# A change to a kernel

A Trainium2 kernel in Tile for eight cores. Each change is traced through the code before it is run; then its result is given, and at the end why.

## The inputs

From the reference program:

~~~python
D_MODEL = 1024
BATCH = 1
SEQ = 1024
DEPTH = 1
A_WIDTH = 256
A_GROUPS = 4
A_GDIM = A_WIDTH // A_GROUPS
CHUNK = 128
B_WIDTH = 256
POOL_WINDOWS = (2, 4, 8, 16)
B_GROUPS = len(POOL_WINDOWS)
B_GDIM = B_WIDTH // B_GROUPS
C_HEADS = 4
C_HEAD_DIM = 64
C_VDIM = 2 * C_HEAD_DIM
C_QK_WIDTH = C_HEADS * 2 * C_HEAD_DIM
C_V_WIDTH = C_HEADS * C_VDIM
Q_BLOCK = 128
N_BUCKETS = 32
MAX_EXACT = 16
MAX_DISTANCE = 128
IN_COLS = 2 * A_WIDTH + B_WIDTH + 2 * C_QK_WIDTH + C_V_WIDTH
N_BRANCH = 3
D_FF = 2816
CONV_WIDTH = 3
EPS = 1e-6
kernel_name = 'hybrid_gated_parallel_block'
_drawn_inputs = setup_float32
def setup_float32(seed: int = 0) -> dict:
    key = jax.random.key(0)
    ks = jax.random.split(key, 24)
    L, D = DEPTH, D_MODEL
    def nrm(k, shape, scale):
        return jax.random.normal(k, shape, jnp.float32) * scale
    def gain(k, shape):
        return 1.0 + nrm(k, shape, 0.05)
    return {
        'x': nrm(ks[0], (BATCH, SEQ, D), 1.0),
        'attn_norm_g': gain(ks[1], (L, D)),
        'w_in': nrm(ks[2], (L, D, IN_COLS), D ** -0.5),
        'w_gate': nrm(ks[3], (L, D, N_BRANCH * D), D ** -0.5),
        'b_gate': nrm(ks[4], (L, N_BRANCH * D), 0.01),
        'sgu_ln_g': gain(ks[5], (L, A_WIDTH)),
        'sgu_ln_b': nrm(ks[6], (L, A_WIDTH), 0.01),
        'sgu_w': nrm(ks[7], (L, A_GROUPS, CHUNK, CHUNK), CHUNK ** -0.5),
        'sgu_b': gain(ks[8], (L, A_GROUPS, CHUNK)),
        'proj_a': nrm(ks[9], (L, A_WIDTH, D), A_WIDTH ** -0.5),
        'pool_w': nrm(ks[10], (L, B_GROUPS, B_GDIM, B_GDIM), B_GDIM ** -0.5),
        'pool_scale': gain(ks[11], (L, B_WIDTH)),
        'proj_b': nrm(ks[12], (L, B_WIDTH, D), B_WIDTH ** -0.5),
        'diff_lam': nrm(ks[13], (L, 4, C_HEAD_DIM), 0.1),
        'diff_subln_g': gain(ks[14], (L, C_VDIM)),
        'proj_c': nrm(ks[15], (L, C_V_WIDTH, D), C_V_WIDTH ** -0.5),
        'w_out': nrm(ks[16], (L, D, D), D ** -0.5),
        'ffn_norm_g': gain(ks[17], (L, D)),
        'w_up': nrm(ks[18], (L, D, 2 * D_FF), D ** -0.5),
        'conv_w': nrm(ks[19], (L, CONV_WIDTH, D_FF), CONV_WIDTH ** -0.5),
        'conv_b': nrm(ks[20], (L, D_FF), 0.01),
        'w_down': nrm(ks[21], (L, D_FF, D), D_FF ** -0.5),
        'rel_bias': nrm(ks[22], (N_BUCKETS, C_HEADS), 0.5),
        'final_norm_g': gain(ks[23], (D,)),
    }
def setup_float32(seed=0):
    import zlib
    import numpy as np
    out = dict(_drawn_inputs(seed))
    spreads = {}
    factors = {'b_gate': 8.0,
     'sgu_ln_g': 4.987,
     'sgu_ln_b': 59.285,
     'sgu_b': 3.891,
     'pool_scale': 2.778,
     'diff_lam': 8.0,
     'diff_subln_g': 2.968,
     'conv_b': 24.651,
     'ffn_norm_g': 3.481}
    for name, (base, spread) in spreads.items():
        noise = np.random.default_rng([zlib.crc32(name.encode()), seed]).standard_normal(out[name].shape)
        drawn = base * np.exp(spread * noise) if base else spread * noise
        out[name] = jnp.asarray(drawn.astype(out[name].dtype))
    for name, factor in factors.items():
        out[name] = (out[name] * factor).astype(out[name].dtype)
    return out
def setup_inputs():
    return {k: jnp.asarray(v).astype(jnp.bfloat16) for k, v in setup_float32(0).items()}
~~~

## The kernel

This version passes the check below. Parts that the changes do not touch are left out, as marked.

~~~python
import math
import ml_dtypes
import numpy as np
import concourse.bass as bass
from concourse import mybir
from concourse.kernels.custom_comms.operand import DstId, remote_transfer
from concourse.libnrt import PhysicalAddress, logical_to_physical_core_id
from concourse.replica_groups import get_dma_mask_from_physical
BF = mybir.dt.bfloat16
F32 = mybir.dt.float32
ACT = mybir.ActivationFunctionType
ALU = mybir.AluOpType
AX = mybir.AxisListType
GROUP = [list(range(8))]
NBF = ml_dtypes.bfloat16
NEG = -1e30
def input_shard_spec():
    return {
        "x": (None, ("core_a", "core_b", "hbm"), None),
        "rel_bias": (None, ("core_a", "core_b")),
        "w_down": (None, "hbm", None),
        "conv_w": (None, None, "hbm"),
        "conv_b": (None, "hbm"),
    }
def _bucket(r):
    n = max(r, 0)
    if n < 16:
        return n
    v = 16 + int(np.float32(np.log(np.float32(n) / np.float32(16))) / np.float32(math.log(8.0)) * np.float32(16))
    return min(v, 31)
def _consts():
    cb = np.zeros((128, 448), np.float32)
# ... lines 33 to 36 left out
    for r in range(128):
        cb[r, 384 + r % 64] = 1.0
    oh = np.zeros((2, 33, 512), np.float32)
    for j in range(2):
        for side in range(2):
            for b in range(2):
                delta = 0 if side == 0 else 64 * (2 * j - 1)
                for n in range(127):
                    r = 128 * (1 - b) + delta + 63 - n
                    col = (side * 2 + b) * 128 + n
                    if r < 0:
                        oh[j, 32, col] = 1.0
                    else:
                        oh[j, _bucket(r), col] += 1.0
                        oh[j, 31, col] -= 1.0
    pc = np.zeros((8, 128, 40), np.float32)
    wins = (2, 4, 8, 16)
    for c in range(8):
        for p in range(128):
            for blk in range(2):
                w = wins[2 * blk + p // 64]
                for t in range(16):
                    pc[c, p, blk * 16 + t] = w / min(t + 1, w) if c == 0 else 1.0
                pc[c, p, 37 + blk] = 1.0 / w
            pc[c, p, 32] = 0.0 if c == 0 else 1.0
            odd = c % 2 == 1
            pc[c, p, 33] = 1.0 if odd else 0.0
            pc[c, p, 34] = 1.0 if (not odd and c > 0) else 0.0
            pc[c, p, 35] = 1.0 if (odd and c > 1) else 0.0
            pc[c, p, 36] = 0.0 if odd else 1.0
            pc[c, p, 39] = 0.125
    return cb.astype(NBF), oh.astype(NBF), pc
def _peer(arm, r):
    return logical_to_physical_core_id(arm.logical - arm.logical % 8 + r, arm.node_id_4)
def _mask(arm, a, b):
    return get_dma_mask_from_physical(_peer(arm, a), _peer(arm, b))
def _bits(m):
    return bin(m).count("1")
def kernel(tc, ins, outs):
    nc = tc.nc
    out = outs[0]
    V, S, G, T = nc.vector, nc.scalar, nc.gpsimd, nc.tensor
# ... lines 79 to 82 left out
    pid = nc.partition_id()
    def send(cc, arm, r, dst_rank, src, dst):
        me = arm.logical % 8
        pa = PhysicalAddress.from_phys(_peer(arm, dst_rank))
        m = _mask(arm, me, dst_rank)
        return remote_transfer(dst_ids=[DstId(rid=pa.rid, pnc=pa.pnc)], dma_engine_mask=m, remote_sem=r.sem, src=src, dst=dst)
    def a2a(dst, src):
        with tc.collective(replica_groups=GROUP, shared_outs=[dst[:]], sems=1, alternate_barrier_sems=True) as cc:
            (r,) = cc.sems
            inc = cc.remote_dma_broadcast_einops(dst[:], src[:], remote_sem=r, rearrange="R p S f -> S p R f")
            cc.wait_inc(r, inc, acquire=[dst[:]])
    def pair(dst, src):
        with tc.collective(replica_groups=GROUP, shared_outs=[dst[:]], sems=1, alternate_barrier_sems=True) as cc:
            (r,) = cc.sems
            for arm in tc.SwitchCoreId([mybir.EngineType.Pool], n=128):
                me = arm.logical % 8
                cc.remote_dma_fused([send(cc, arm, r, me ^ 1, src[:], dst[:])])
                n = _bits(_mask(arm, me, me ^ 1))
            cc.wait_inc(r, n, acquire=[dst[:]])
    loads = []
    def after(i, *deps):
        for d in deps:
            tc.add_manual_dep(
                i.ins,
                d.ins.name,
                mybir.DependencyInfo(mybir.DependencyClass.Sync, mybir.DependencyReason.DATA),
                reason="load pacing",
            )
    def order(i, dep):
        tc.add_manual_dep(
            i.ins,
            dep.ins.name,
            mybir.DependencyInfo(mybir.DependencyClass.NoSync, mybir.DependencyReason.SCHED_ONLY),
            reason="queue order",
        )
    last_small = [None]
    def chained(dst, src, dep=None):
        i = nc.sync.dma_start(dst, src)
        if dep is not None:
            after(i, dep)
        if last_small[0] is not None:
            order(i, last_small[0])
        last_small[0] = i
    def load(dst, src, gate=2, dep=None):
        i = nc.sync.dma_start(dst, src)
        if dep is not None:
            after(i, dep)
        if len(loads) >= gate:
            after(i, loads[-gate])
        loads.append(i)
        return i
    with (
        tc.sbuf_pool(name="wt", bufs=1) as wt,
        tc.sbuf_pool(name="sb", bufs=1) as sb,
        tc.sbuf_pool(name="sb2", bufs=2) as sb2,
        tc.tile_pool(name="dr", bufs=1, space=bass.MemoryType.DRAM) as dr,
    ):
        x_sb = sb.tile([128, 1024], BF, name="x_sb")
        cb = sb.tile([128, 448], BF, name="cb")
        prA = sb.tile([8, 128], BF, name="prA")
        prB = sb.tile([72, 128], BF, name="prB")
        pc = sb.tile([128, 40], F32, name="pc")
        nc.sync.dma_start(x_sb[:], ins["x"][0])
        nc.sync.dma_start(cb[:], cb_d[:])
        nc.sync.dma_start(prA[:], ins["attn_norm_g"].rearrange("o (k p) -> (o k) p", p=128))
        ident = cb[:, 0:128]
        jmat = cb[0:64, 128:256]
        tri = cb[:, 256:384]
        e2 = cb[:, 384:448]
        mhalf = sb.tile([128, 8], F32, name="mhalf")
        warm = sb.tile([128, 1], F32, name="warm")
        ones = sb.tile([1, 128], BF, name="ones")
        V.memset(mhalf[:], -0.5)
        V.memset(warm[:], 1.0)
        V.memset(ones[:], 1.0)
        dummy = sb.tile([128, 512], BF, name="dummy")
        V.memset(dummy[:], 1.0)
        G.tensor_tensor(warm[:], warm[:], mhalf[:, 0:1], op=ALU.pow)
        warm2 = sb.tile([128, 1], F32, name="warm2")
        S.activation(warm2[:], mhalf[:, 0:1], ACT.Gelu)
        wab = [wt.tile([128, 4, 768], BF, name=f"wab{i}") for i in range(2)]
        w_in = ins["w_in"][0].rearrange("(k p) n -> p k n", p=128)
        for i in range(2):
            nc.sync.dma_start(wab[i][:], w_in[:, 4 * i : 4 * i + 4, 0:768])
        wqkv = wt.tile([128, 3, 8, 128], BF, name="wqkv")
        head = pid // 2
        def load_qkv(i, **kw):
            load(wqkv[:, i, :, :], w_in[:, :, bass.ds(head * 128 + (768 + 512 * i), 128)], **kw)
        sguw = sb.tile([128, 4, 128], BF, name="sguw")
        lng = sb.tile([128, 256], BF, name="lng")
        lnb = sb.tile([128, 256], BF, name="lnb")
        bs = sb.tile([1, 512], BF, name="bs")
        nc.gpsimd.dma_start(bs[:], ins["sgu_b"].rearrange("o g t -> o (g t)"))
        relb = sb.tile([33, 1], BF, name="relb")
        V.memset(relb[:], NEG)
        nc.gpsimd.dma_start(relb[0:32, :], ins["rel_bias"][:, :])
        oh = sb.tile([33, 512], BF, name="oh")
        nc.sync.dma_start(oh[:], oh_d[bass.ds(pid % 2, 1), :, :].rearrange("o p f -> (o p) f"))
        load_qkv(1)
        dl = sb.tile([128, 256], BF, name="dl")
        nc.gpsimd.dma_start(dl[:], ins["diff_lam"].rearrange("o a d -> o (a d)").partition_broadcast(128))
        pwd = sb.tile([128, 2, 128], BF, name="pwd")
        V.memset(pwd[:], 0.0)
        pwv = ins["pool_w"][0].rearrange("(b g) c d -> g c b d", g=2)
        bgv = ins["b_gate"].rearrange("o (k p) -> (o k) p", p=128)
        rvd = dr.tile([1, 512], BF, name="rvd")
        rvs = sb.tile([1, 512], BF, name="rvs")
        hank = sb.tile([64, 4, 64], BF, name="hank")
        rvap = rvd[:]
        def load_mid(dep):
            load_qkv(0, dep=dep)
            load_qkv(2)
            order(loads[-1], loads[-2])
            last_small[0] = loads[-1]
            chained(hank[:], bass.AP(tensor=rvap.tensor, offset=rvap.offset, ap=[[1, 64], [128, 4], [1, 64]]))
        def load_small(dep):
            wgv = ins["w_gate"][0].rearrange("(k p) n -> p k n", p=128)
            load(wg[0][:], wgv[:, :, bass.ds(head * 256, 256)], dep=dep)
            order(loads[-1], last_small[0])
            last_small[0] = loads[-1]
            chained(sguw[:], ins["sgu_w"][0].rearrange("g t s -> t g s"))
            chained(lng[:], ins["sgu_ln_g"][0:1, :].partition_broadcast(128))
            chained(lnb[:], ins["sgu_ln_b"][0:1, :].partition_broadcast(128))
            for g in range(2):
                q = 64 * g
                chained(pwd[q : q + 64, :, q : q + 64], pwv[g])
            chained(pc[:], pc_d[bass.ds(pid, 1), :, :].rearrange("o p f -> (o p) f"))
        wg = [wt.tile([128, 8, 256], BF, name=f"wg{i}") for i in range(3)]
        pall = wt.tile([128, 8, 1024], BF, name="pall")
        pa, pb, pcw = pall[:, 0:2, :], pall[:, 2:4, :], pall[:, 4:8, :]
        wo = [wt.tile([128, 2, 1024], BF, name=f"wo{i}") for i in range(4)]
        fg = sb.tile([128, 1024], BF, name="fg")
# ... lines 215 to 220 left out
        def load_up(gi, half, dep=None):
            f0, nf = fgroups[gi]
            tag = {2: ("wg0", "wg1"), 3: ("wo0", "wo1"), 4: ("wab0", "wab1")}.get(gi, (f"wup{gi}_0", f"wup{gi}_1"))[half]
            w = wt.tile([128, 8, 128 * nf], BF, name=f"wup{gi}_{half}", tag=tag)
            load(w[:], wupv[:, :, bass.ds(par * 1408 + (2816 * half + 128 * f0), 128 * nf)], dep=dep)
            wup[gi][half] = w
        def load_down(gi, dep=None):
            f0, nf = fgroups[gi]
            wd = wt.tile([128, nf, 1024], BF, name=f"wdn{gi}", tag="wo2" if gi == 3 else f"wdn{gi}")
            load(wd[:], wdv[:, f0 : f0 + nf, :], dep=dep)
            wdn[gi] = wd
        def load_rest(dep, dep1):
            wgv = ins["w_gate"][0].rearrange("(k p) n -> p k n", p=128)
            for i in range(1, 3):
                load(wg[i][:], wgv[:, :, bass.ds(head * 256 + 1024 * i, 256)], dep=(None, dep1, None)[i])
                if i == 1:
                    order(loads[-1], last_small[0])
            load(pa, ins["proj_a"][0].rearrange("(k p) n -> p k n", p=128))
            load(pb, ins["proj_b"][0].rearrange("(k p) n -> p k n", p=128))
            pcv = ins["proj_c"][0].rearrange("(k p) n -> p k n", p=128)
            for i in range(2):
                load(pcw[:, 2 * i : 2 * i + 2, :], pcv[:, 2 * i : 2 * i + 2, :])
            wov = ins["w_out"][0].rearrange("(k p) n -> p k n", p=128)
            for i in range(4):
                load(wo[i][:], wov[:, 2 * i : 2 * i + 2, :])
            load_up(0, 0)
            load_up(0, 1)
            load_down(0)
            load_up(1, 0)
        def rms(x_ap, rows, name, n_out, eps=1e-6):
            junk = sb.tile([128, 1024], BF, name="junk", tag="junk")
            ss = sb.tile([rows, 1], F32, name=f"ss_{name}")
            rr = sb.tile([rows, 1], F32, name=f"rr_{name}")
            S.activation(junk[0:rows, :], x_ap, ACT.Square, scale=1.0 / 32.0, accum_out=ss[:])
            G.tensor_scalar(ss[:], ss[:], eps, None, op0=ALU.add)
            G.tensor_tensor(rr[:], ss[:], mhalf[0:rows, 0:1], op=ALU.pow)
            return rr
        with (
            tc.sbuf_pool(name="ea", bufs=1) as ea,
# ... lines 260 to 262 left out
        ):
            def mt(shape, dt=F32):
                return psM.tile(shape, dt, name="m", tag="m")
            def gt(shape, dt=F32):
                return psGt.tile(shape, dt, name="g", tag="g")
            dps = gt([128, 512])
            for i in range(7):
                T.matmul(dps[:], lhsT=dummy[:, 0:128], rhs=dummy[:], start=True, stop=True)
            gps = mt([128, 8], BF)
            T.transpose(gps[:], prA[:], cb[0:8, 0:8])
            ag = sb.tile([128, 8], F32, name="ag")
            V.tensor_copy(ag[:], gps[:])
            dg1 = sb.tile([128, 128], BF, name="dg1")
            ssx = sb.tile([128, 2], F32, name="ssx")
            rr = sb.tile([128, 1], F32, name="rr")
            junk = sb.tile([128, 1024], BF, name="junk", tag="junk")
# ... lines 279 to 282 left out
            hT = sb.tile([128, 8, 128], BF, name="hT")
            hsends = [ea.tile([128, 8, 256], BF, name=f"hsend{i}") for i in range(2)]
            halls = [ea.tile([128, 8, 256], BF, name=f"hall{i}") for i in range(2)]
            V.tensor_scalar(dg1[:], ident, rr[:, 0:1], None, op0=ALU.mult)
            def transposed(dst, src, dg, gain):
                for k0, nk, alloc in ((0, 4, mt), (4, 1, mt), (5, 3, gt)):
                    tp = alloc([128, nk, 128])
                    for k in range(nk):
                        lt = T.matmul(tp[:, k, :], lhsT=src[:, 128 * (k0 + k) : 128 * (k0 + k) + 128], rhs=dg[:], start=True, stop=True)
                    if k0 < 5:
                        ks = slice(k0, k0 + nk)
                        V.tensor_tensor(dst[:, ks, :], tp[:], gain[:, ks].unsqueeze(2).broadcast_to([128, nk, 128]), op=ALU.mult)
                    else:
                        for k in range(nk):
                            S.activation(dst[:, k0 + k, :], tp[:, k, :], ACT.Copy, scale=gain[:, k0 + k : k0 + k + 1])
                return lt
            ltr = transposed(hT, x_sb, dg1, ag)
            for i in range(6):
                dm = T.matmul(dps[:], lhsT=dummy[:, 0:128], rhs=dummy[:], start=True, stop=True)
                if i == 0:
                    after(dm, ltr)
            for hf in range(2):
                ks4 = slice(4 * hf, 4 * hf + 4)
                hsv = hsends[hf][:].rearrange("p s (k t) -> p s k t", k=4)
                for s in range(8):
                    j = s % 2
                    if s < 6:
                        cp = V.tensor_copy(hsv[:, s], hT[:, ks4, 64 * j : 64 * j + 64])
                    else:
                        cpa = S.activation(hsv[:, s], hT[:, ks4, 64 * j : 64 * j + 64], ACT.Copy)
            for br in range(3):
                order(S.dma_start(prB[8 + 2 * br : 10 + 2 * br, :], ins["b_gate"].rearrange("o (k p) -> (o k) p", p=128)[bass.ds(head * 2 + 8 * br, 2), :]), cpa)
            order(G.dma_start(prB[14:16, :], ins["pool_scale"].rearrange("o (k p) -> (o k) p", p=128)), rpow)
            order(G.dma_start(prB[0:8, :], ins["ffn_norm_g"].rearrange("o (k p) -> (o k) p", p=128)), rpow)
            order(G.dma_start(prB[16:17, :], ins["diff_subln_g"][:, :]), rpow)
            order(G.dma_start(prB[17:50, :], ins["conv_w"].rearrange("o w (f p) -> (o w f) p", p=128)), rpow)
            order(G.dma_start(prB[50:61, :], ins["conv_b"].rearrange("o (f p) -> (o f) p", p=128)), rpow)
            with tc.collective(replica_groups=GROUP, shared_outs=[halls[0][:], halls[1][:]], sems=2, alternate_barrier_sems=True) as cc:
                incs = [cc.remote_dma_broadcast_einops(halls[i][:], hsends[i][:], remote_sem=cc.sems[i], rearrange="R p S f -> S p R f") for i in range(2)]
                for i in range(2):
                    cc.wait_inc(cc.sems[i], incs[i], acquire=[halls[i][:]])
            def hav(k):
                return halls[k // 4][:].rearrange("p r (k t) -> p k r t", k=4)[:, k % 4]
            hkt = ea.tile([128, 8, 512], BF, name="hkt")
            for q in range(4):
                hk = V.tensor_copy(hkt[:, 2 * q : 2 * q + 2, :].rearrange("p k (r t) -> p k r t", r=8), halls[q // 2][:].rearrange("p r (k t) -> p k r t", k=4)[:, 2 * (q % 2) : 2 * (q % 2) + 2])
            rvp = gt([1, 512])
            T.matmul(rvp[:], lhsT=relb[:], rhs=oh[:], start=True, stop=True)
            after(S.activation(rvs[:], rvp[:], ACT.Copy), cpa)
            nc.sync.dma_start(rvd[:], rvs[:])
            load_mid(cp)
            def wabk(k, a, b):
                return wab[k // 4][:, k % 4, a:b]
            up = mt([128, 2, 128])
            for b in range(2):
                for k in range(8):
                    T.matmul(up[:, b, :], lhsT=wabk(k, 128 * b, 128 * b + 128), rhs=hT[:, k, :], start=k == 0, stop=k == 7)
            uT = ea.tile([128, 2, 128], BF, name="uT")
            S.activation(uT[:], up[:], ACT.Gelu)
            vp = gt([128, 256])
            for k in range(8):
                T.matmul(vp[:], lhsT=hT[:, k, :], rhs=wabk(k, 256, 512), start=k == 0, stop=k == 7)
            vg = ea.tile([128, 256], F32, name="vg")
            gelu1 = S.activation(vg[:], vp[:], ACT.Gelu)
            zp = mt([128, 2, 128])
            for b in range(2):
                for k in range(8):
                    T.matmul(zp[:, b, :], lhsT=wabk(k, 512 + 128 * b, 640 + 128 * b), rhs=hT[:, k, :], start=k == 0, stop=k == 7)
            zb = ea.tile([128, 2, 144], F32, name="zb")
            zl = ea.tile([128, 2, 16], F32, name="zl")
            zr = ea.tile([128, 2, 16], F32, name="zr")
            S.activation(zb[:, :, 16:144], zp[:], ACT.Copy)
            V.tensor_copy(zl[:], zb[:, :, 128:144])
            V.memset(zr[:], 0.0)
            kk = ea.tile([128, 512], BF, name="kk")
            kp2 = ea.tile([128, 512], BF, name="kp2")
            kv = ea.tile([128, 512], BF, name="kv")
            vp2 = ea.tile([128, 512], BF, name="vp2")
            kp = mt([128, 512])
            for k in range(8):
                klast = T.matmul(kp[:], lhsT=wqkv[:, 1, k, :], rhs=hav(k), start=k == 0, stop=k == 7)
            kev = V.tensor_copy(kk[:], kp[:])
            load_small(kev)
            qp = mt([128, 512])
            for k in range(8):
                qlast = T.matmul(qp[:], lhsT=wqkv[:, 0, k, :], rhs=hav(k), start=k == 0, stop=k == 7)
                if k == 0:
                    order(qlast, klast)
            qbd = ea.tile([128, 8, 128], BF, name="qbd")
            G.memset(qbd[0:64, :, 64:128], 0.0)
            G.memset(qbd[64:128, :, 0:64], 0.0)
            S.activation(qbd[0:64, :, 0:64], qp[0:64, :].rearrange("p (b t) -> p b t", b=8), ACT.Copy, scale=0.125)
            qd = V.tensor_scalar(qbd[64:128, :, 64:128], qp[64:128, :].rearrange("p (b t) -> p b t", b=8), 0.125, None, op0=ALU.mult)
            vvp = gt([128, 4, 128])
            for m in range(4):
                for k in range(8):
                    vm = T.matmul(vvp[:, m, :], lhsT=hkt[:, k, 128 * m : 128 * m + 128], rhs=wqkv[:, 2, k, :], start=k == 0, stop=k == 7)
                    if m == k == 0:
                        order(vm, qlast)
            vev = S.activation(kv[:], vvp[:].rearrange("p m d -> p (m d)"), ACT.Copy)
            with tc.collective(replica_groups=GROUP, shared_outs=[kp2[:], vp2[:], zr[:]], sems=2, alternate_barrier_sems=True) as cc:
                rk, rv = cc.sems
                for arm in tc.SwitchCoreId([mybir.EngineType.Pool], n=128):
                    me = arm.logical % 8
                    n = _bits(_mask(arm, me ^ 1, me))
                    cc.remote_dma_fused([send(cc, arm, rk, me ^ 1, kk[:], kp2[:])])
                    if me < 7:
                        cc.remote_dma_fused([send(cc, arm, rv, me + 1, zl[:], zr[:])])
                    cc.wait_inc(rk, n, acquire=[kp2[:]])
                    cc.remote_dma_fused([send(cc, arm, rv, me ^ 1, kv[:], vp2[:])])
                    if me > 0:
                        n += _bits(_mask(arm, me - 1, me))
                    cc.wait_inc(rv, n, acquire=[vp2[:], zr[:]])
            pps = gt([128, 61], BF)
            after(T.transpose(pps[:], prB[0:61, :], cb[0:61, 0:61]), qlast)
            pT = sb.tile([128, 61], F32, name="pT")
            V.tensor_copy(pT[:], pps[:])
            fgn, bgt, psc = pT[:, 0:8], pT[:, 8:14], pT[:, 14:16]
            cw, cbias = pT[:, 17:50], pT[:, 50:61]
            hbg = sb.tile([128, 6], F32, name="hbg")
            V.tensor_scalar(hbg[:], bgt, 0.5, None, op0=ALU.mult)
            sg = sb.tile([128, 1], F32, name="sg")
# ... lines 405 to 407 left out
            lpr = sb.tile([128, 2, 64], F32, name="lpr")
            after(V.tensor_tensor(lpr[:], dlv[:, :, 0, :], dlv[:, :, 1, :], op=ALU.mult), cp)
            lsum = sb.tile([128, 2], F32, name="lsum")
            V.tensor_reduce(lsum[:], lpr[:], axis=AX.X, op=ALU.add)
            lexp = sb.tile([128, 2], F32, name="lexp")
            after(S.activation(lexp[:], lsum[:], ACT.Exp), gelu1)
            cvec = sb.tile([128, 1], F32, name="cvec")
            V.memset(cvec[:], 1.0)
            V.tensor_scalar(cvec[64:128, :], lexp[64:128, 1:2], lexp[64:128, 0:1], 0.2, op0=ALU.subtract, op1=ALU.subtract)
            ysend = ea.tile([128, 8, 64], BF, name="ysend")
            yc = ea.tile([128, 8, 64], BF, name="yc")
            ss8 = sb.tile([64, 8], F32, name="ss8")
            r8 = sb.tile([64, 8], F32, name="r8")
            ks, vs = (kk, kp2), (kv, vp2)
            gsab = ea.tile([128, 8, 256], BF, name="gsab", tag="hsend0")
            gsc = ea.tile([128, 8, 128], BF, name="gsc")
            tgab = ea.tile([128, 8, 256], BF, name="tgab", tag="hall0")
            tgcc = ea.tile([128, 8, 128], BF, name="tgcc")
            tgc = ea.tile([128, 3, 8, 128], BF, name="tgc")
            last_tanh, last_exp, last_sq, last_on, last_t, last_at, last_av = [None], [None], [None], [None], [None], [None], [None]
            def gates(i):
                br, b = divmod(i, 2)
                gp = gt([128, 512])
                for k in range(8):
                    gm = T.matmul(gp[:], lhsT=wg[br][:, k, 128 * b : 128 * b + 128], rhs=hkt[:, k, :], start=k == 0, stop=k == 7)
                    if i == 5 and k == 0:
                        after(gm, last_av[0])
                dst = gsab[:, :, 64 * i : 64 * i + 64] if br < 2 else gsc[:, :, 64 * b : 64 * b + 64]
                last_tanh[0] = S.activation(dst, gp[:].rearrange("p (s t) -> p s t", s=8), ACT.Tanh, bias=hbg[:, i : i + 1], scale=0.5)
            def unpack(src, br, off, copy):
                for b in range(2):
                    o = tgc[:, br].rearrange("p (h b) (j t) -> p b h j t", b=2, j=2)[:, b]
                    u = copy(o, src[:, :, off + 64 * b : off + 64 * b + 64].rearrange("p (h j) t -> p h j t", j=2))
                return u
            acc = ea.tile([128, 8, 128], BF, name="acc")
            mg = ea.tile([128, 8, 128], BF, name="mg", tag="qbd")
            def project(pp, q, w, y, nk, dep=None):
                for b in range(4):
                    blk = 4 * q + b
                    for k in range(nk):
                        mm = T.matmul(pp[:, b, :], lhsT=w[:, k, 128 * blk : 128 * blk + 128], rhs=y(k), start=k == 0, stop=k == nk - 1)
                        if dep is not None and b == 0 and k == 0:
                            after(mm, dep)
                return pp
            def gated_ab(q):
                qs = slice(4 * q, 4 * q + 4)
                for br, w, y in ((0, pa, yaT), (1, pb, ybT)):
                    pp = pab[q][br]
                    if br == 0:
                        V.scalar_tensor_tensor(acc[:, qs], tgc[:, 0, qs], 1.0, pp, op0=ALU.add, op1=ALU.mult)
                    else:
                        tmp = sb2.tile([128, 4, 128], BF, name="gtmp")
                        V.scalar_tensor_tensor(tmp[:], tgc[:, 1, qs], 1.0, pp, op0=ALU.add, op1=ALU.mult)
                        G.tensor_tensor(acc[:, qs], acc[:, qs], tmp[:], op=ALU.add)
            reds, Ps, aTs = {}, {}, {}
            osb = ea.tile([64, 8, 128], F32, name="osb")
            def att_a(i):
                n = 64 * (i + 1)
                sp = psS.tile([128, 2, 512], F32, name="sp", tag="sp")
                for side in range(2):
                    T.matmul(sp[:, side, 0:n], lhsT=qbd[:, i, :], rhs=ks[side][:, 0:n], start=True, stop=False)
                    if i == 0:
                        T.matmul(sp[:, side, 0:64], lhsT=jmat, rhs=hank[:, 2 * side + 1, :], start=False, stop=True)
                    else:
                        T.matmul(sp[:, side, n - 128 : n], lhsT=jmat, rhs=hank[:, 2 * side : 2 * side + 2, :], start=False, stop=True)
                nm = sb2.tile([128, 1], F32, name="nm", bufs=3)
                reds[i] = V.tensor_reduce(nm[:], sp[:, :, 0:n], axis=AX.XY, op=ALU.max, negate=True)
                P = sb2.tile([128, 2, 512], BF, name="P", bufs=3)
                if i % 2 == 0:
                    V.memset(P[:, :, n : n + 64], 0.0)
                rs = sb2.tile([128, 1], F32, name="rs", bufs=3)
                last_exp[0] = S.activation(P[:, :, 0:n], sp[:, :, 0:n], ACT.Exp, bias=nm[:, 0:1], accum_out=rs[:])
                ri = sb2.tile([128, 1], F32, name="ri", bufs=3)
                V.reciprocal(ri[:], rs[:])
                C = sb2.tile([128, 64], BF, name="C", bufs=3)
                V.tensor_scalar(C[:], e2, ri[:, 0:1], cvec[:, 0:1], op0=ALU.mult, op1=ALU.mult)
                Ps[i] = (P, C)
            def att_b(i):
                P, C = Ps[i]
                m_n = (i + 2) // 2
                at = mt([128, 8, 64])
                for side in range(2):
                    for m in range(m_n):
                        T.matmul(at[:, side * m_n + m, :], lhsT=P[:, side, 128 * m : 128 * m + 128], rhs=C[:], start=True, stop=True)
                aT = sb2.tile([128, 8, 64], BF, name="aT", bufs=3)
                last_at[0] = V.tensor_copy(aT[:, 0 : 2 * m_n, :], at[:, 0 : 2 * m_n, :])
                aTs[i] = aT
            def att_c(i):
                aT = aTs[i]
                m_n = (i + 2) // 2
                ob = mt([64, 128])
                for idx in range(2 * m_n):
                    side, m = divmod(idx, m_n)
                    last_av[0] = T.matmul(ob[:], lhsT=aT[:, idx, :], rhs=vs[side][:, 128 * m : 128 * m + 128], start=idx == 0, stop=idx == 2 * m_n - 1)
                junk = sb2.tile([64, 128], F32, name="junk2")
                last_sq[0] = S.activation(junk[:], ob[:], ACT.Square, scale=1.0 / math.sqrt(128.0), accum_out=ss8[:, i : i + 1])
                S.activation(osb[:, i, :], ob[:], ACT.Copy)
            def finish(lo, hi):
                nn = hi - lo
                sl = slice(lo, hi)
                G.tensor_scalar(r8[:, sl], ss8[:, sl], 1e-5, None, op0=ALU.add)
                G.tensor_tensor(r8[:, sl], r8[:, sl], mhalf[0:64, 0:nn], op=ALU.pow)
                on = sb2.tile([64, 4, 128], BF, name="on")
                last_on[0] = V.tensor_tensor(on[:, 0:nn], osb[:, sl], r8[:, sl].unsqueeze(2).broadcast_to([64, nn, 128]), op=ALU.mult)
                ot = mt([128, 4, 64], BF)
                for i in range(nn):
                    last_t[0] = T.transpose(ot[:, i, :], on[:, i, :], cb[0:64, 0:64])
                V.tensor_scalar(ysend[:, sl, :], ot[:, 0:nn, :], sg[:, 0:1], None, op0=ALU.mult)
# ... lines 516 to 519 left out
            st = sb.tile([128, 6], F32, name="st")
            mv = sb.tile([128, 2], F32, name="mv")
            after(V.bn_stats(st[:], vg[:]), reds[6])
            V.bn_aggr(mv[:], st[:])
            vr = sb.tile([128, 1], F32, name="vr")
# ... lines 525 to 528 left out
            vn = ea.tile([128, 256], BF, name="vn")
            V.tensor_tensor(vn[:], vg[:], lnb[:], op=ALU.add)
            wsp = mt([128, 4, 128], BF)
            for g in range(4):
                T.transpose(wsp[:, g, :], sguw[:, g, :], ident)
            wsT = sb.tile([128, 4, 128], BF, name="wsT")
            V.tensor_tensor(wsT[:], wsp[:], tri.unsqueeze(1).broadcast_to([128, 4, 128]), op=ALU.mult)
            mp = gt([128, 4, 128])
            T.matmul(mp[:].rearrange("p g t -> p (g t)"), lhsT=ones[:], rhs=bs[:], start=True, stop=False)
            for g in range(4):
                T.matmul(mp[:, g, :], lhsT=vn[:, 128 * (g // 2) : 128 * (g // 2) + 128], rhs=wsT[:, g, :], start=False, stop=g == 3)
            yaT = sb.tile([128, 2, 128], BF, name="yaT")
# ... lines 541 to 554 left out
            att_b(3)
            zbc = V.tensor_copy(zb[:, :, 0:16], zr[:])
            after(zbc, reds[3])
            s2 = ea.tile([128, 2, 144], F32, name="s2")
            s4 = ea.tile([128, 2, 144], F32, name="s4")
            s8 = ea.tile([128, 144], F32, name="s8")
            s16 = ea.tile([128, 144], F32, name="s16")
            s2i = V.tensor_tensor(s2[:, :, 1:144], zb[:, :, 1:144], zb[:, :, 0:143], op=ALU.add)
            V.tensor_tensor(s4[:, :, 3:144], s2[:, :, 3:144], s2[:, :, 1:142], op=ALU.add)
            V.tensor_tensor(s8[:, 7:144], s4[:, 1, 7:144], s4[:, 1, 3:140], op=ALU.add)
            V.tensor_tensor(s16[64:128, 15:144], s8[64:128, 15:144], s8[64:128, 7:136], op=ALU.add)
            pTm = ea.tile([128, 2, 128], BF, name="pTm")
            for (ap, blk, p0) in ((s2[0:64, 0], 0, 0), (s4[64:128, 0], 0, 64), (s8[0:64], 1, 0), (s16[64:128], 1, 64)):
                p1 = p0 + 64
                V.tensor_tensor(ap[:, 16:32], ap[:, 16:32], pc[p0:p1, 16 * blk : 16 * blk + 16], op=ALU.mult)
                V.scalar_tensor_tensor(pTm[p0:p1, blk, :], ap[:, 16:144], pc[p0:p1, 37 + blk : 38 + blk], zb[p0:p1, blk, 16:144], op0=ALU.mult, op1=ALU.subtract)
            att_a(1)
            att_c(3)
# ... lines 573 to 576 left out
            at10s = psS.tile([128, 2, 512], F32, name="sp", tag="sp")
            at10 = at10s[:, 0, 0:256].rearrange("p (b t) -> p b t", b=4)
            for i in range(2):
                P, C = Ps[i]
                for side in range(2):
                    T.matmul(at10[:, 2 * i + side, :], lhsT=P[:, side, 0:128], rhs=C[:], start=True, stop=True)
            aT10 = sb2.tile([128, 8, 64], BF, name="aT", bufs=3)
            at10c = V.tensor_copy(aT10[:, 0:4, :], at10)
            ob10 = mt([64, 2, 128])
            for i in range(2):
                for side in range(2):
                    last_av[0] = T.matmul(ob10[:, i, :], lhsT=aT10[:, 2 * i + side, :], rhs=vs[side][:, 0:128], start=side == 0, stop=side == 1)
            for i in range(2):
                junk = sb2.tile([64, 128], F32, name="junk2")
                last_sq[0] = S.activation(junk[:], ob10[:, i, :], ACT.Square, scale=1.0 / math.sqrt(128.0), accum_out=ss8[:, i : i + 1])
            S.activation(osb[:, 0:2, :], ob10[:], ACT.Copy)
            finish(2, 4)
            after(last_on[0], at10c)
            finish(0, 2)
            for i in range(4):
# ... lines 597 to 599 left out
            gates(5)
            with tc.collective(replica_groups=GROUP, shared_outs=[tgcc[:], yc[:]], sems=2, alternate_barrier_sems=True) as cc:
                ry, rg = cc.sems
                iy = cc.remote_dma_broadcast_einops(yc[:], ysend[:], remote_sem=ry, rearrange="R p S f -> S p R f")
                ig = cc.remote_dma_broadcast_einops(tgcc[:], gsc[:], remote_sem=rg, rearrange="R p S f -> S p R f")
                cc.wait_inc(ry, iy, acquire=[yc[:]])
                cc.wait_inc(rg, ig, acquire=[tgcc[:]])
            gelu_warm = S.activation(warm2[:], warm[:], ACT.Sqrt)
            after(gelu_warm, last_tanh[0])
            after(gelu_warm, last_exp[0])
            after(gelu_warm, last_sq[0])
            ybps = psS.tile([128, 2, 512], F32, name="sp", tag="sp")
            ybp = ybps[:, 0, 0:256].rearrange("p (b t) -> p b t", b=2)
            ybT = sb.tile([128, 2, 128], BF, name="ybT")
# ... lines 614 to 620 left out
            q1 = psS.tile([128, 2, 512], F32, name="sp", tag="sp")
# ... lines 622 to 628 left out
            xo = [psS.tile([128, 2, 512], F32, name="sp", tag="sp")[:, 0, :], gt([128, 512])[:]]
            def w_out(n, k):
                T.matmul(xo[n], lhsT=mg[:, k, :], rhs=wo[k // 2][:, k % 2, 512 * n : 512 * n + 512], start=k == 0, stop=k == 7)
            pps2 = [project(mt([128, 4, 128]), q, pcw, lambda k: yc[:, 2 * k : 2 * k + 2, :], 4) for q in range(2)]
            for q in range(2):
                pp = pps2[q]
                gated_ab(q)
                for e in range(2):
                    k0 = 4 * q + 2 * e
                    tmp = sb2.tile([128, 2, 128], BF, name="gtmp2")
# ... lines 639 to 655 left out
            x1 = sb.tile([128, 1024], F32, name="x1")
            for n, k in [(n, k) for k in range(4) for n in range(2)] + [(n, k) for n in range(2) for k in range(4, 8)]:
                w_out(n, k)
            ssf = sb.tile([128, 2], F32, name="ssf")
            r2 = sb.tile([128, 1], F32, name="r2")
            x1b = sb.tile([128, 1024], BF, name="x1b")
            dg2 = sb.tile([128, 128], BF, name="dg2")
            for n in range(2):
                sl = slice(512 * n, 512 * n + 512)
                xb = V.scalar_tensor_tensor(x1b[:, sl], xo[n], 0.5, x_sb[:, sl], op0=ALU.mult, op1=ALU.add)
                junk = sb.tile([128, 1024], BF, name="junk", tag="junk")
# ... lines 667 to 675 left out
            hO = sb.tile([128, 8, 128], BF, name="hO")
            hP = sb.tile([128, 8, 128], BF, name="hP")
# ... lines 678 to 683 left out
            hl = sb.tile([128, 8, 2], BF, name="hl")
            V.tensor_copy(hl[:], hO[:, :, 126:128])
            rec = sb.tile([128, 8, 2], BF, name="rec")
            V.memset(rec[:], 0.0)
            with tc.collective(replica_groups=GROUP, shared_outs=[hP[:], rec[:]], sems=1, alternate_barrier_sems=True) as cc:
                (r,) = cc.sems
                for arm in tc.SwitchCoreId([mybir.EngineType.Pool], n=128):
# ... lines 691 to 699 left out
                    for t_ in tr:
                        cc.remote_dma_fused([t_])
                    cc.wait_inc(r, n, acquire=[hP[:], rec[:]])
        with tc.tile_pool(name="la", bufs=1, reuse_waits="tile") as la:
            hx = la.tile([128, 8, 260], BF, name="hx")
# ... lines 705 to 713 left out
            th = la.tile([128, 2, 8, 2], BF, name="th")
# ... lines 715 to 718 left out
            gu = la.tile([128, 11, 2, 128], BF, name="gu")
            with (
                tc.tile_pool(name="psA", bufs=8, space=bass.MemoryType.PSUM, reuse_waits="tile") as psA,
            ):
                dacc = {}
                def down(f, blk, n):
                    gi = min(f // 2, 4)
                    T.matmul(dacc[blk][n][:], lhsT=gu[:, f, blk, :], rhs=wdn[gi][:, f - 2 * gi, 512 * n : 512 * n + 512], start=f == 0, stop=f == 10)
                NOWN = 4
                def own_first(f, gp, uq):
                    gi = min(f // 2, 4)
                    fs = slice(128 * (f - 2 * gi), 128 * (f - 2 * gi) + 128)
                    for k in range(8):
                        T.matmul(gp[:, 2:130], lhsT=wup[gi][0][:, k, fs], rhs=hO[:, k, :], start=k == 0, stop=k == 7)
                    for k in range(8):
                        T.matmul(uq[:, 0, :], lhsT=wup[gi][1][:, k, fs], rhs=hO[:, k, :], start=k == 0, stop=k == 7)
                for f in range(11):
                    gi = min(f // 2, 4)
                    fo = 128 * (f - 2 * gi)
                    if f == 0:
                        fb = [(psA.tile([128, 260], F32, name="gp", tag="b"), psA.tile([128, 2, 128], F32, name="uq", tag="b")) for _ in range(NOWN)]
# ... lines 740 to 746 left out
                    else:
                        if f == NOWN:
                            dacc[1] = [psA.tile([128, 512], F32, name=f"da1{n}", tag="b") for n in range(2)]
                        gp = psA.tile([128, 260], F32, name="gp", tag="b")
                        uq = psA.tile([128, 2, 128], F32, name="uq", tag="b")
# ... lines 752 to 764 left out
                    cv = sb2.tile([128, 2, 128], F32, name="cv")
# ... lines 766 to 768 left out
                    ge = sb2.tile([128, 2, 128], F32, name="ge")
# ... lines 770 to 777 left out
                part = la.tile([128, 1024], BF, name="part")
                prec = la.tile([128, 1024], BF, name="prec")
# ... lines 780 to 782 left out
                y = la.tile([128, 1024], F32, name="y")
                ssz = la.tile([128, 3], F32, name="ssz")
                r3 = la.tile([128, 1], F32, name="r3")
# ... lines 786 to 788 left out
                for i, (c0, c1) in enumerate(cols):
                    da = psA.tile([128, c1 - c0], F32, name=f"dq{i}", tag="b")
# ... lines 791 to 798 left out
                    junk = sb.tile([128, 1024], BF, name="junk", tag="junk")
# ... lines 800 to 804 left out
            yo = la.tile([128, 1024], BF, name="yo")
# ... lines 806 to 808 left out
            gat = wt.tile([128, 8, 1024], BF, name="gat", tag="pall")
            ov = out[0].rearrange("(r p) f -> p r f", p=128)
            with tc.collective(replica_groups=GROUP, shared_outs=[gat[:]], sems=4, alternate_barrier_sems=True) as cc:
                sems = cc.sems
                for arm in tc.SwitchCoreId([mybir.EngineType.Pool, mybir.EngineType.SP, mybir.EngineType.Activation], n=128):
                    me = arm.logical % 8
                    if me == 0:
                        tot = sum(_bits(_mask(arm, p, 0)) for p in range(1, 8))
                        cc.wait_entry_barrier(synchronizes=[gat[:]])
                        for q in range(4):
                            cs = slice(256 * q, 256 * q + 256)
                            cc.wait_inc(sems[q], tot, acquire=[gat[:, :, cs]])
                            nc.sync.dma_start(ov[:, 1:8, cs], gat[:, 1:8, cs])
                        nc.scalar.dma_start(out[0, 0:128, :], yo[:])
# ... lines 823 to 827 left out
~~~

## The check

Each version is built for the chip and then run in the instruction-level simulator with its race detector on. The run must end, and the outputs must be finite and agree with the reference within bounds. A version can fail by a data race, a semaphore race, a deadlock, NaN or inf, wrong values, a read of memory that it has not written, or a refusal by the build. The simulator fills memory that was never written with NaN and refuses most reads of bytes that still belong to an earlier tile. Tile gives a tile its slot at its first write; tiles of one tag take their slots in the order in which the code first writes them, while other ready work may be reordered; a deadlock over slots is found when the kernel is built. The race detector takes semaphore waits and drains, with what follows from them, as order. Queue order serves between TensorE's matmuls and transposes, except in the row-tile case below; on another engine it does not order a compute instruction's write after an earlier compute instruction's read, whatever the distance. It also counts as data races, when nothing orders them, two engines on one PSUM bank and 32-partition quadrant, reads included; two matmuls from different row tiles of one tiling mode into one bank and quadrant; and two Pool instructions in which different Q7 cores both read or both write the same 16 partitions, the cores being counted from each operand's start partition. A wait on an engine's compute instruction covers its earlier compute instructions. Most reads of SBUF or PSUM bytes last written under another tensor's name are refused, padding included.

## Change 1, to the kernel above

~~~diff
--- before.py
+++ after.py
@@ -160,10 +160,11 @@
         G.tensor_tensor(warm[:], warm[:], mhalf[:, 0:1], op=ALU.pow)
         warm2 = sb.tile([128, 1], F32, name="warm2")
         S.activation(warm2[:], mhalf[:, 0:1], ACT.Gelu)
-        wab = [wt.tile([128, 4, 768], BF, name=f"wab{i}") for i in range(2)]
+        wabA = wt.tile([128, 8, 512], BF, name="wabA", tag="wab0")
+        wabB = wt.tile([128, 8, 256], BF, name="wabB", tag="wab1")
         w_in = ins["w_in"][0].rearrange("(k p) n -> p k n", p=128)
         for i in range(2):
-            nc.sync.dma_start(wab[i][:], w_in[:, 4 * i : 4 * i + 4, 0:768])
+            nc.sync.dma_start(wabA[:, 4 * i : 4 * i + 4, :], w_in[:, 4 * i : 4 * i + 4, 0:512])
         wqkv = wt.tile([128, 3, 8, 128], BF, name="wqkv")
         head = pid // 2
         def load_qkv(i, **kw):
@@ -192,6 +193,8 @@
         def load_mid(dep):
             load_qkv(0, dep=dep)
             load_qkv(2)
+            order(loads[-1], loads[-2])
+            load(wabB[:], w_in[:, :, 512:768])
             order(loads[-1], loads[-2])
             last_small[0] = loads[-1]
             chained(hank[:], bass.AP(tensor=rvap.tensor, offset=rvap.offset, ap=[[1, 64], [128, 4], [1, 64]]))
@@ -297,7 +300,7 @@
                             S.activation(dst[:, k0 + k, :], tp[:, k, :], ACT.Copy, scale=gain[:, k0 + k : k0 + k + 1])
                 return lt
             ltr = transposed(hT, x_sb, dg1, ag)
-            for i in range(6):
+            for i in range(4):
                 dm = T.matmul(dps[:], lhsT=dummy[:, 0:128], rhs=dummy[:], start=True, stop=True)
                 if i == 0:
                     after(dm, ltr)
@@ -326,13 +329,9 @@
             hkt = ea.tile([128, 8, 512], BF, name="hkt")
             for q in range(4):
                 hk = V.tensor_copy(hkt[:, 2 * q : 2 * q + 2, :].rearrange("p k (r t) -> p k r t", r=8), halls[q // 2][:].rearrange("p r (k t) -> p k r t", k=4)[:, 2 * (q % 2) : 2 * (q % 2) + 2])
-            rvp = gt([1, 512])
-            T.matmul(rvp[:], lhsT=relb[:], rhs=oh[:], start=True, stop=True)
-            after(S.activation(rvs[:], rvp[:], ACT.Copy), cpa)
-            nc.sync.dma_start(rvd[:], rvs[:])
             load_mid(cp)
             def wabk(k, a, b):
-                return wab[k // 4][:, k % 4, a:b]
+                return wabA[:, k, a:b] if b <= 512 else wabB[:, k, a - 512 : b - 512]
             up = mt([128, 2, 128])
             for b in range(2):
                 for k in range(8):
@@ -342,17 +341,15 @@
             vp = gt([128, 256])
             for k in range(8):
                 T.matmul(vp[:], lhsT=hT[:, k, :], rhs=wabk(k, 256, 512), start=k == 0, stop=k == 7)
+            rvp = gt([1, 512])
+            T.matmul(rvp[:], lhsT=relb[:], rhs=oh[:], start=True, stop=True)
+            after(S.activation(rvs[:], rvp[:], ACT.Copy), cpa)
+            nc.sync.dma_start(rvd[:], rvs[:])
             vg = ea.tile([128, 256], F32, name="vg")
             gelu1 = S.activation(vg[:], vp[:], ACT.Gelu)
-            zp = mt([128, 2, 128])
-            for b in range(2):
-                for k in range(8):
-                    T.matmul(zp[:, b, :], lhsT=wabk(k, 512 + 128 * b, 640 + 128 * b), rhs=hT[:, k, :], start=k == 0, stop=k == 7)
             zb = ea.tile([128, 2, 144], F32, name="zb")
             zl = ea.tile([128, 2, 16], F32, name="zl")
             zr = ea.tile([128, 2, 16], F32, name="zr")
-            S.activation(zb[:, :, 16:144], zp[:], ACT.Copy)
-            V.tensor_copy(zl[:], zb[:, :, 128:144])
             V.memset(zr[:], 0.0)
             kk = ea.tile([128, 512], BF, name="kk")
             kp2 = ea.tile([128, 512], BF, name="kp2")
@@ -379,6 +376,12 @@
                     vm = T.matmul(vvp[:, m, :], lhsT=hkt[:, k, 128 * m : 128 * m + 128], rhs=wqkv[:, 2, k, :], start=k == 0, stop=k == 7)
                     if m == k == 0:
                         order(vm, qlast)
+            zp = mt([128, 2, 128])
+            for b in range(2):
+                for k in range(8):
+                    T.matmul(zp[:, b, :], lhsT=wabk(k, 512 + 128 * b, 640 + 128 * b), rhs=hT[:, k, :], start=k == 0, stop=k == 7)
+            S.activation(zb[:, :, 16:144], zp[:], ACT.Copy)
+            V.tensor_copy(zl[:], zb[:, :, 128:144])
             vev = S.activation(kv[:], vvp[:].rearrange("p m d -> p (m d)"), ACT.Copy)
             with tc.collective(replica_groups=GROUP, shared_outs=[kp2[:], vp2[:], zr[:]], sems=2, alternate_barrier_sems=True) as cc:
                 rk, rv = cc.sems
@@ -386,10 +389,10 @@
                     me = arm.logical % 8
                     n = _bits(_mask(arm, me ^ 1, me))
                     cc.remote_dma_fused([send(cc, arm, rk, me ^ 1, kk[:], kp2[:])])
+                    cc.wait_inc(rk, n, acquire=[kp2[:]])
+                    cc.remote_dma_fused([send(cc, arm, rv, me ^ 1, kv[:], vp2[:])])
                     if me < 7:
                         cc.remote_dma_fused([send(cc, arm, rv, me + 1, zl[:], zr[:])])
-                    cc.wait_inc(rk, n, acquire=[kp2[:]])
-                    cc.remote_dma_fused([send(cc, arm, rv, me ^ 1, kv[:], vp2[:])])
                     if me > 0:
                         n += _bits(_mask(arm, me - 1, me))
                     cc.wait_inc(rv, n, acquire=[vp2[:], zr[:]])
~~~

### Trace

1. Hunks in order.
   - (a) `wab` becomes `wabA` [128, 8, 512] with tag wab0 and `wabB` [128, 8, 256] with tag wab1. Two DMAs fill columns 0:512.
   - (b) `load_mid` gains the `wabB` load and one more `order`.
   - (c) Dummy matmuls into `dps` drop from 6 to 4.
   - (d) The `rvp` matmul, the `rvs` copy and the `rvd` DMA leave the place before `load_mid(cp)`; `wabk` is re-indexed.
   - (e) That block reappears after the `vp` matmuls; `zp`, its copy and `zl` leave.
   - (f) `zp`, `zb` and `zl` reappear after `vvp`.
   - (g) The `zl` send moves behind the `rk` wait and the `kv` send.

2. Hunk (a), shapes and tags. At i=0 the DMA fills k 0:4 of `wabA`, and at i=1 k 4:8, each from w_in columns 0:512, so every byte is written. Per partition `wabA` takes 8·512·2 = 8192 bytes and `wabB` 4096. The later `load_up` with gi=4 shares the tags; `down` indexes it with f - 2·4 up to 2, so nf=3 and 8·384·2 = 6144 bytes. Slot wab0 grows from 6144 to 8192, and wab1 stays at 6144. The growth is 2 KiB and the pool total cannot be formed from the printed lines. The tag order remains `wabA`/`wabB` first, `wup4` later.

3. `wabk` indices. `up` at b=0 asks for 0:128 and at b=1 for 128:256, both from `wabA`. `vp` asks for 256:512, and b=512 satisfies `b <= 512`. `zp` asks for 512:640 and 640:768, which become `wabB` 0:128 and 128:256. All lie in bounds, and the `wabB` load is traced before the `zp` matmuls read it.

4. Load pacing in (b). Before `load_mid`, loads = [q1]. q0 meets len 1, so it has no gate. q2 waits on q1. `wabB` waits on q0 and is ordered after q2. `hank` is then ordered after `wabB`, and wg0 later waits on q2 and is ordered after `hank`. All these edges point backward, so no cycle appears among them.

5. `dps` and the gt slots. The gt tile of `transposed` is written while `dps` still has its `dm` writes ahead, and the first `dm` is ordered after `ltr`, the last matmul of that tile. Two gt tiles are therefore live at once and the pool has at least two slots. The sequence is now `dps`, tp, `vp`, `rvp`, `vvp`. `vp` and `rvp` can hold both slots; `gelu1` and the `rvs` copy each free one without needing the other. Dropping two dummy matmuls removes no named wait.

6. mt order after (f): `up`, `kp`, `qp`, `zp`. Each is emptied by an instruction that needs no later mt tile. `zb` columns 16:144 are written before `zl` reads 128:144, and `zl` is written before the collective sends it.

7. Semaphores in (g). Does any core wait for something sent behind its own wait in a cycle? Core 0 sends `kk`, waits for core 1's `kk`, which core 1 sends before waiting, and then sends `kv` and `zl`. Core 3 expects on `rv` the mask counts of `kv` from 2 and `zl` from 2; core 4 those of `kv` from 5 and `zl` from 3; core 7 both from 6. The `rv` wait asks for the full total and acquires both buffers, so arrival order is irrelevant. Core 7 sends no `zl` and core 0 adds no count, so the totals agree.

8. The moved `rvd` block. Who writes `rvd` before `hank` reads it? The reader is in `load_mid`: `chained(hank[:], bass.AP(tensor=rvap.tensor, offset=rvap.offset, ...))`, with `rvap = rvd[:]`. Its reads span offsets 0 to 63+3·128+63 = 510 of the 512 elements. The only printed writer is `nc.sync.dma_start(rvd[:], rvs[:])`.
   Formerly that line came directly before `load_mid(cp)`. Now `load_mid(cp)` is called right after the `hkt` copies, and the write is traced after the `vp` matmuls.
   Dependencies follow traced order, so the read precedes the first write. The later write becomes a write after a read and cannot supply the data. `hank`'s other edges (`wabB`, through `order`) do not concern `rvd`.

9. Consequence. `rvd` comes from the DRAM pool and has no bytes written when `hank` fetches it; under the check that memory holds NaN or has no owner. `hank` feeds `T.matmul(sp[:, side, ...], lhsT=jmat, rhs=hank[...])` in every `att_a`, but the offending access is the DMA itself, which comes earlier. The build might instead object to a tile read before its first write.

10. Weighing. Steps 2 to 7 close without a fault. Step 8 holds on every schedule, since the reader is traced ahead of the sole writer. The forecast is a read of never-written memory at the `hank` load; a build-time objection or a slot deadlock is a lesser possibility, and NaN would only follow later.

Verdict before the run: it reads memory that it has not written, or goes out of bounds (chance of passing: 3 in 100).

### Result

The version produced NaN or inf.

~~~text
concourse.bass_interp.WorkerFailure: Worker process crashed during simulation: 1 (exit code 1), 2 (exit code 1), 3 (exit code 1), 4 (exit code 1), 5 (exit code 1), 6 (exit code 1), 7 (exit code 1), 8 (exit code 1)
Worker 1 raised bass_rust.NonfiniteError: rvd_154 has 16384 nan elements, 100%
(The other workers' errors are in this exception's `raised`, and on stderr.)
~~~

## Trying a fix

Step 8 found it: the 16384 NaN elements of `rvd_154` are `hank`'s 64·4·64 reads. The moved `rvd` write must be traced before that read. Moving `chained(hank[:], ...)` behind it keeps the later `rvp` block and the `wabB` loading; restoring the block would undo the move.

~~~diff
--- before.py
+++ after.py
@@ -198,5 +198,4 @@
             order(loads[-1], loads[-2])
             last_small[0] = loads[-1]
-            chained(hank[:], bass.AP(tensor=rvap.tensor, offset=rvap.offset, ap=[[1, 64], [128, 4], [1, 64]]))
         def load_small(dep):
             wgv = ins["w_gate"][0].rearrange("(k p) n -> p k n", p=128)
@@ -346,4 +345,5 @@
             after(S.activation(rvs[:], rvp[:], ACT.Copy), cpa)
             nc.sync.dma_start(rvd[:], rvs[:])
+            chained(hank[:], bass.AP(tensor=rvap.tensor, offset=rvap.offset, ap=[[1, 64], [128, 4], [1, 64]]))
             vg = ea.tile([128, 256], F32, name="vg")
             gelu1 = S.activation(vg[:], vp[:], ACT.Gelu)
~~~

The `hank` load now depends on the traced `rvd` write. `last_small[0]` still names the `wabB` load there, and `load_small(kev)` comes later, so `hank` and `wg0` keep their backward edges. No tile, byte or semaphore count is added. The remaining risk is a second fault that the NaN hid, in the moved `zp` block or `zl` send; steps 6 and 7 found none there, so a pass is likely. Chance of passing: 87 in 100.

The patched version passed the check.

The run confirms that the repair cures the fault for this check; the patched version was not run on a chip. The `hank` load waits for the one printed `rvd` write, an order that its data needs. Nothing of the change is given up: only the point in the trace where `hank` is issued moves. The printed code shows no second place to mend. The two hunks were tested together, so neither is proven alone.

## Why change 1 failed

Tile takes dependencies from traced order, so a read traced before its only write has nothing to wait for. In the first kernel, the write's place just before `load_mid(cp)` protected the `hank` line.

On a chip (not run) the printed code does harm too: `hank` would take whatever that DRAM held, and `att_a` adds it to the scores through `jmat`. Only leftover bytes that happened to be right would hide it.

The trace in hindsight. The forecast named the right fault; the run classed it as NaN or inf. Step 8 decided it, and its span 63+3·128+63 = 510 recounts.

Step 7, "waits for core 1's `kk`": false, since `cc.wait_inc` by default executes nothing and here does not hold the `kv` send; later users of `kp2` wait. Its conclusion, no cycle and matching totals, stands.

Step 10, "NaN would only follow later": false; the message counts nan in `rvd` itself, at the `hank` read.

Step 2, "`down` indexes it": false; `down` indexes `wdn`, while `own_first` indexes the `wup` tiles, with the same f - 2·gi.

Step 5's bound of at least two slots follows from the printed `after(dm, ltr)`; the exact count is on a left-out line. Step 2's `nf=3` is an inference, as `fgroups` is left out. The result settles step 9's doubt: the build accepted the read. The patched version, which keeps the other edits of the change, settles the rest for the check.

To carry over. When a producer block is moved in a Tile kernel, find every reader of what it writes, including readers inside helper functions, and check that the helper's call is still traced after the write.
